# A change to a kernel

A Trainium2 kernel in Tile for eight cores. Each change is traced through the code before it is run; then its result is given, and at the end why.

## The inputs

From the reference program:

~~~python
D_MODEL = 1024
BATCH = 1
SEQ = 512
DEPTH = 1
HEAD_DIM = 64
MIX_WIDTH = D_MODEL
DIFF_VDIM = 2 * HEAD_DIM
DIFF_HEADS = (MIX_WIDTH // 2) // DIFF_VDIM
SB_HEADS = (MIX_WIDTH // 2) // HEAD_DIM
DIFF_QK = DIFF_HEADS * 2 * HEAD_DIM
DIFF_V = DIFF_HEADS * DIFF_VDIM
SB_W = SB_HEADS * HEAD_DIM
IN_COLS = 2 * DIFF_QK + DIFF_V + 3 * SB_W
Q_BLOCK = 128
N_GROUPS = 4
EXPERTS_PER_GROUP = 8
TOP_K_IN_GROUP = 2
D_EXPERT = 256
N_MOD = 6
EPS = 1e-6
kernel_name = "hymba_diff_stickbreak_hmoe_block"
_drawn_inputs = setup_float32
def setup_float32(seed: int = 0) -> dict:
    key = jax.random.key(0)
    ks = jax.random.split(key, 24)
    f32 = jnp.float32
    L, D, d = DEPTH, D_MODEL, HEAD_DIM
    G, E, F = N_GROUPS, EXPERTS_PER_GROUP, D_EXPERT
    nrm = lambda k, shape, s: jax.random.normal(k, shape, f32) * s
    return {
        "x": nrm(ks[0], (BATCH, SEQ, D), 1.0),
        "c": nrm(ks[1], (BATCH, D), 1.0),
        "w_ada": nrm(ks[2], (L, D, N_MOD * D), 0.5 * D ** -0.5),
        "b_ada": nrm(ks[3], (L, N_MOD * D), 0.02),
        "g_attn": 1.0 + nrm(ks[4], (L, D), 0.05),
        "w_in": nrm(ks[5], (L, D, IN_COLS), D ** -0.5),
        "q_norm_g": 1.0 + nrm(ks[6], (L, d), 0.05),
        "k_norm_g": 1.0 + nrm(ks[7], (L, d), 0.05),
        "lambda_q1": nrm(ks[8], (L, d), 0.1),
        "lambda_k1": nrm(ks[9], (L, d), 0.1),
        "lambda_q2": nrm(ks[10], (L, d), 0.1),
        "lambda_k2": nrm(ks[11], (L, d), 0.1),
        "diff_out_g": 1.0 + nrm(ks[12], (L, DIFF_VDIM), 0.05),
        "sb_out_g": 1.0 + nrm(ks[13], (L, d), 0.05),
        "w_out": nrm(ks[14], (L, MIX_WIDTH, D), MIX_WIDTH ** -0.5),
        "g_ffn": 1.0 + nrm(ks[15], (L, D), 0.05),
        "w_group": nrm(ks[16], (L, D, G), D ** -0.5),
        "b_group": nrm(ks[17], (L, G), 0.01),
        "w_erouter": nrm(ks[18], (L, G, D, E), D ** -0.5),
        "b_expert": nrm(ks[19], (L, G, E), 0.01),
        "w1": nrm(ks[20], (L, G, E, D, F), D ** -0.5),
        "w3": nrm(ks[21], (L, G, E, D, F), D ** -0.5),
        "w2": nrm(ks[22], (L, G, E, F, D), F ** -0.5),
    }
def setup_float32(seed=0):
    import zlib
    import numpy as np
    out = dict(_drawn_inputs(seed))
    spreads = {}
    factors = {'g_attn': 3.439,
     'q_norm_g': 6.832,
     'k_norm_g': 7.317,
     'lambda_q1': 4.368,
     'lambda_k1': 8.0,
     'lambda_q2': 8.0,
     'diff_out_g': 5.338,
     'sb_out_g': 4.548,
     'g_ffn': 3.164,
     'b_group': 8.0,
     'b_expert': 8.0}
    for name, (base, spread) in spreads.items():
        noise = np.random.default_rng([zlib.crc32(name.encode()), seed]).standard_normal(out[name].shape)
        drawn = base * np.exp(spread * noise) if base else spread * noise
        out[name] = __import__('jax').numpy.asarray(drawn.astype(out[name].dtype))
    for name, factor in factors.items():
        out[name] = (out[name] * factor).astype(out[name].dtype)
    return out
def setup_inputs():
    return {k: jnp.asarray(v).astype(jnp.bfloat16) for k, v in setup_float32(0).items()}
~~~

## The kernel

This version passes the check below.

~~~python
import numpy as np
import ml_dtypes
import concourse.bass as bass
from concourse import mybir
BF = mybir.dt.bfloat16
F32 = mybir.dt.float32
F32R = mybir.dt.float32r
AF = mybir.ActivationFunctionType
ALU = mybir.AluOpType
AX = mybir.AxisListType
GROUPS = [list(range(8))]
NEG = -1.0e30
EPS = 1e-6
CAP = 64
SYNC_DEP = mybir.DependencyInfo(mybir.DependencyClass.Sync, mybir.DependencyReason.DATA)
def input_shard_spec():
    e = (None, ("core_a", "core_b"), "hbm", None, None)
    return {"w1": e, "w3": e, "w2": e}
def _alibi():
    s = np.arange(512)
    t = np.zeros((8, 2, 512))
    for r in range(8):
        slope = 2.0 ** (-2.0 * (r // 2 + 1))
        t[r, 0] = slope * 128 * (s // 128)
        t[r, 1] = slope * (s % 128)
    return t.astype(ml_dtypes.bfloat16)
def kernel(tc, ins, outs):
    nc = tc.nc
    V, S, G, T, SP = nc.vector, nc.scalar, nc.gpsimd, nc.tensor, nc.sync
    pid = nc.partition_id()
    alibi_d = nc.inline_tensor(_alibi(), name="alibi_tab")
    with tc.sbuf_pool(name="sb", bufs=1) as P, tc.psum_pool(name="ps", bufs=7) as PP, tc.psum_pool(name="pw", bufs=1) as PW:
        pools = [P]
        def sb(name, shape, dt=F32):
            return pools[-1].tile(shape, dt, name=name)
        def keep(name, shape, dt=F32):
            return P.tile(shape, dt, name=name)
        def bank(name, dt=F32, n=512):
            return PP.tile([128, n], dt, name=name, tag="bank")
        warm_ps = PW.tile([128, 512], F32, name="warm_ps")
        def keep_warm(n):
            for _ in range(n):
                T.matmul(warm_ps[:], zerob[:, 0:128], warm_rhs[:], start=True, stop=True)
        def after(inst, earlier, why):
            tc.add_manual_dep(inst.ins, earlier.ins.name, SYNC_DEP, reason=why)
        def exchange(out_ap, in_ap, stream=None, **how):
            red = "reduce" in how
            with tc.collective(replica_groups=GROUPS, shared_ins=[in_ap] if red else [], shared_outs=[out_ap], sems=1, stream=stream) as cc:
                (recv,) = cc.sems
                inc = cc.remote_dma_broadcast_einops(out_ap, in_ap, remote_sem=recv, **how)
                cc.wait_inc(recv, inc, acquire=[out_ap], acquire_for_writing=[in_ap] if red else [])
        phase_a = tc.sbuf_pool(name="pa", bufs=1)
        pools.append(phase_a.__enter__())
        cin = keep("cin", [8, 128], BF)
        SP.dma_start(out=cin[:], in_=ins["c"].rearrange("o (k p) -> (o k) p", p=128))
        wada = ins["w_ada"][0]
        wada1 = sb("wada1", [128, 8, 256], BF)
        S.dma_start(out=wada1[:], in_=wada.rearrange("(k p) (j c) -> p k j c", p=128, c=256)[:, :, bass.ds(pid, 1), :].rearrange("p k o c -> p k (o c)"))
        rows = keep("rows", [96, 128], BF)
        V.memset(rows[:], 0.0)
        S.dma_start(out=rows[8:16, :], in_=ins["g_attn"].rearrange("o (k p) -> (o k) p", p=128))
        S.dma_start(out=rows[24:72, :], in_=ins["b_ada"].rearrange("o (k p) -> (o k) p", p=128))
        x = sb("x", [128, 4, 1024], BF)
        xsrc = ins["x"][0].rearrange("(b p) d -> p b d", p=128)
        SP.dma_start(out=x[:, 0:2, :], in_=xsrc[:, 0:2, :])
        SP.dma_start(out=x[:, 2:4, :], in_=xsrc[:, 2:4, :])
        SP.dma_start(out=rows[72:73, 0:64], in_=ins["q_norm_g"][:, :])
        SP.dma_start(out=rows[73:74, 0:64], in_=ins["k_norm_g"][:, :])
        W = sb("W", [128, 8, 448], BF)
        w64 = ins["w_in"][0].rearrange("(k p) (j c) -> p k j c", p=128, c=64)
        w128 = ins["w_in"][0].rearrange("(k p) (j c) -> p k j c", p=128, c=128)
        head = pid // 2
        def colchunk(view, idx):
            return view[:, :, bass.ds(idx, 1), :].rearrange("p k o c -> p k (o c)")
        wload = []
        for i, (c0, c1, view, idx) in enumerate((
            (0, 64, w64, pid + 8), (64, 128, w64, pid + 32), (128, 192, w64, pid), (192, 256, w64, pid + 24),
            (256, 384, w128, head + 8), (384, 448, w64, pid + 40),
        )):
            wload.append(SP.dma_start(out=W[:, :, c0:c1], in_=colchunk(view, idx)))
        onesf = keep("onesf", [128, 128])
        V.memset(onesf[:], 1.0)
        ones = keep("ones", [128, 128], BF)
        V.memset(ones[:], 1.0)
        ones_neg = keep("ones_neg", [128, 128], BF)
        V.memset(ones_neg[:], -1.0)
        zerob = keep("zerob", [128, 128], BF)
        V.memset(zerob[:], 0.0)
        warm_rhs = keep("warm_rhs", [128, 512], BF)
        V.memset(warm_rhs[:], 0.0)
        onesr = keep("onesr", [128, 2], F32R)
        V.tensor_copy(onesr[:], onesf[:, 0:2])
        mhalf = keep("mhalf", [128, 4])
        V.memset(mhalf[:], -0.5)
        epst = keep("epst", [128, 1])
        V.memset(epst[:], EPS)
        colscale = keep("colscale", [128, 1])
        V.memset(colscale[:], 1.0)
        V.memset(colscale[64:128, :], 0.125)
        rows2 = keep("rows2", [16, 128], BF)
        V.memset(rows2[:], 0.0)
        gvec = keep("gvec", [128, 1])
        V.memset(gvec[:], 1.0)
        dummy = keep("dummy", [1, 8])
        behind = []
        def made(name, src, fill, op, base, cm, step, dt=BF):
            t = keep(name, [128, 128], dt)
            inst = G.affine_select(out=t[:], in_=src[:], pattern=[[step, 128]], compare_op=op, fill=fill, base=base, channel_multiplier=cm)
            if behind:
                after(inst, behind[0], "GpSimd is free for the exchange")
            return t
        ident = made("ident", ones, 0.0, ALU.is_equal, 0, 1, -1)
        identf = made("identf", onesf, 0.0, ALU.is_equal, 0, 1, -1, F32)
        ordered = tc.manual_schedule(engines={mybir.EngineType.PE, mybir.EngineType.Activation, mybir.EngineType.DVE})
        ordered.__enter__()
        S.activation(dummy[:, 0:1], epst[0:1, :], AF.Silu)
        keep_warm(4)
        cT_ps = bank("cvec_ps", BF)
        T.transpose(cT_ps[:, 0:8], cin[:], ident[0:8, 0:8])
        sc_f = sb("sc_f", [128, 8])
        S.activation(sc_f[:], cT_ps[:, 0:8], AF.Silu)
        cs = sb("cs", [128, 8, 2], BF)
        V.tensor_copy(cs[:, :, 0], sc_f[:])
        V.tensor_tensor(cs[:, :, 1], sc_f[:], cs[:, :, 0], ALU.subtract)
        def ada(w, m_count, name):
            ps = bank(name + "_ps")
            for m in range(m_count):
                for k in range(8):
                    T.matmul(ps[:, 2 * m:2 * m + 2], w[:, k, m * 128:(m + 1) * 128], cs[:, k, :], start=(k == 0), stop=(k == 7))
            mine = sb(name + "_mine", [128, m_count])
            last = V.tensor_reduce(mine[:], ps[:, 0:2 * m_count].rearrange("p (m t) -> p m t", t=2), axis=AX.X, op=ALU.add)
            return mine, last
        keep_warm(4)
        m1, m1_inst = ada(wada1, 2, "ada1")
        keep_warm(2)
        mod1 = sb("mod1", [128, 8, 2])
        exchange(mod1[:], m1[:], repeat="R p f -> S p R f")
        for d in wload[2:]:
            after(d, m1_inst, "keep the queue short for the exchange")
        behind.append(m1_inst)
        mask_k = made("mask_k", zerob, NEG, ALU.is_gt, 0, -1, 1)
        tri_neg = made("tri_neg", ones_neg, 0.0, ALU.is_ge, 0, 1, -1)
        mask_q = made("mask_q", zerob, NEG, ALU.is_ge, 0, 1, -1)
        tri_lt = made("tri_lt", ones, 0.0, ALU.is_gt, 0, -1, 1)
        hsel = keep("hsel", [128, 2, 4, 16])
        behind_hsel = G.affine_select(out=hsel[:], in_=onesf[:].rearrange("p (a j q) -> p a j q", a=2, j=4), pattern=[[-16, 2], [-32, 4], [-1, 16]], compare_op=ALU.is_equal, fill=0.0, base=0, channel_multiplier=1)
        after(behind_hsel, m1_inst, "GpSimd is free for the exchange")
        psel = keep("psel", [128, 8, 16], BF)
        behind_psel = G.affine_select(out=psel[:], in_=ones[:].rearrange("p (r q) -> p r q", q=16), pattern=[[-16, 8], [-1, 16]], compare_op=ALU.is_equal, fill=0.0, base=0, channel_multiplier=1)
        after(behind_psel, m1_inst, "GpSimd is free for the exchange")
        psum16 = keep("psum16", [128, 16])
        V.tensor_reduce(psum16[:], psel[:].rearrange("p r q -> p q r"), axis=AX.X, op=ALU.add)
        rsum = keep("rsum", [128, 4, 64], BF)
        V.memset(rsum[:], 0.0)
        for b in range(4):
            G.tensor_copy(rsum[:, b, b * 16:(b + 1) * 16], psum16[:])
        iota1 = keep("iota1", [128, CAP], BF)
        G.iota(iota1[:], [[1, CAP]], base=1, channel_multiplier=0, allow_small_or_imprecise_dtypes=True)
        sel8f = keep("sel8f", [8, 8, 128])
        behind_sel8f = G.affine_select(out=sel8f[:], in_=onesf[0:8, 0:1].unsqueeze(2).to_broadcast([8, 8, 128]), pattern=[[-1, 8], [0, 128]], compare_op=ALU.is_equal, fill=0.0, base=0, channel_multiplier=1)
        after(behind_sel8f, m1_inst, "GpSimd is free for the exchange")
        wada2 = sb("wada2", [128, 8, 512], BF)
        SP.dma_start(out=wada2[:], in_=wada.rearrange("(k p) (j c) -> p k j c", p=128, c=512)[:, :, bass.ds(pid + 4, 1), :].rearrange("p k o c -> p k (o c)"))
        late = []
        al = keep("al", [2, 512], BF)
        late.append(SP.dma_start(out=al[:], in_=alibi_d[bass.ds(pid, 1), :, :].rearrange("o a s -> (o a) s")))
        lamr = keep("lamr", [1, 4, 64], BF)
        for j, nm in enumerate(("lambda_q1", "lambda_k1", "lambda_q2", "lambda_k2")):
            late.append(SP.dma_start(out=lamr[:, j, :], in_=ins[nm][:, :]))
        xo = keep("xo", [64, 1024], BF)
        xq = ins["x"][0].rearrange("(b q p) d -> q b p d", q=8, p=16)
        for b in range(4):
            late.append(SP.dma_start(out=xo[b * 16:(b + 1) * 16, :], in_=xq[bass.ds(pid, 1), b, :, :].rearrange("o p d -> (o p) d")))
        late.append(SP.dma_start(out=rows2[0:8, :], in_=ins["g_ffn"].rearrange("o (k p) -> (o k) p", p=128)))
        late.append(SP.dma_start(out=rows2[8:9, :], in_=ins["diff_out_g"][:, :]))
        late.append(SP.dma_start(out=rows2[9:10, 0:64], in_=ins["sb_out_g"][:, :]))
        late.append(SP.dma_start(out=rows2[9:10, 64:128], in_=ins["sb_out_g"][:, :]))
        brow = keep("brow", [1, 36], BF)
        late.append(SP.dma_start(out=brow[:, 0:4], in_=ins["b_group"][:, :]))
        late.append(SP.dma_start(out=brow[:, 4:36], in_=ins["b_expert"].rearrange("o g e -> o (g e)")))
        Wr = keep("Wr", [128, 8, 36], BF)
        late.append(SP.dma_start(out=Wr[:, :, 0:4], in_=ins["w_group"][0].rearrange("(k p) e -> p k e", p=128)))
        for g in range(4):
            late.append(SP.dma_start(out=Wr[:, :, 4 + 8 * g:12 + 8 * g], in_=ins["w_erouter"][0, g].rearrange("(k p) e -> p k e", p=128)))
        for d in late:
            after(d, m1_inst, "keep the queue short for the exchange")
        wout = keep("wout", [128, 8, 1024], BF)
        w1s = [keep(f"w1_{e}", [128, 8, 256], BF) for e in range(4)]
        w3s = [keep(f"w3_{e}", [128, 8, 256], BF) for e in range(4)]
        w2s = [keep(f"w2_{e}", [128, 2, 1024], BF) for e in range(4)]
        xT = sb("xT", [128, 8, 512], BF)
        junk = wada1[:, 0:4, :].rearrange("p k c -> p (k c)")
        junk2 = wada1[:, 4:8, :].rearrange("p k c -> p (k c)")
        ssq = sb("ssq", [128, 4])
        for hf in range(2):
            for kq in range(2):
                tp = bank("xT_ps", BF, 1024)
                for k in range(4):
                    for b in range(2):
                        T.transpose(tp[:, k * 256 + b * 128:k * 256 + (b + 1) * 128], x[:, hf * 2 + b, (kq * 4 + k) * 128:(kq * 4 + k + 1) * 128], ident[:])
                dst = xT[:, kq * 4:kq * 4 + 4, hf * 256:(hf + 1) * 256]
                src = tp[:].rearrange("p (k t) -> p k t", t=256)
                if kq:
                    S.copy(dst, src)
                else:
                    V.tensor_copy(dst, src)
        rT_ps = bank("rT_ps", BF)
        T.transpose(rT_ps[:, 0:96], rows[:], ident[0:96, 0:96])
        rT = keep("rT", [128, 96])
        V.tensor_copy(rT[:], rT_ps[:, 0:96])
        def over_rows(r, n):
            return r.unsqueeze(2).to_broadcast([128, r.shape[1], n])
        m1f = sb("m1f", [128, 16])
        V.tensor_tensor(m1f[:], mod1[:].rearrange("p r f -> p (r f)"), rT[:, 24:40], ALU.add)
        sh_a = m1f[:, 0:8]
        Ga = sb("Ga", [128, 8])
        V.scalar_tensor_tensor(Ga[:], m1f[:, 8:16], 1.0, rT[:, 8:16], op0=ALU.add, op1=ALU.mult)
        Wh = sb("Wh", [128, 8, 256], BF)
        Wl = sb("Wl", [128, 8, 256], BF)
        Wv = sb("Wv", [128, 8, 2, 192], BF)
        def modulated(hi, lo, src, k):
            S.activation(hi, src, AF.Copy, scale=Ga[:, k:k + 1])
            return V.scalar_tensor_tensor(lo, src, Ga[:, k:k + 1], hi, op0=ALU.mult, op1=ALU.subtract)
        def modulated_qk(g):
            cols = slice(g * 128, (g + 1) * 128)
            for k in range(8):
                modulated(Wh[:, k, cols], Wl[:, k, cols], W[:, k, cols], k)
        modulated_qk(0)
        for b in range(4):
            if b % 2 == 0:
                S.activation(junk, x[:, b, :], AF.Square, accum_out=ssq[:, b:b + 1])
            else:
                V.scalar_tensor_tensor(junk2, x[:, b, :], 1.0, x[:, b, :], op0=ALU.mult, op1=ALU.mult, accum_out=ssq[:, b:b + 1])
        rsx = keep("rsx", [128, 4])
        V.tensor_scalar(rsx[:], ssq[:], 1.0 / 1024, EPS, op0=ALU.mult, op1=ALU.add)
        G.tensor_tensor(rsx[:], rsx[:], mhalf[:], ALU.pow)
        diag = sb("diag", [128, 4, 128])
        G.tensor_tensor(diag[:], identf[:].unsqueeze(1).to_broadcast([128, 4, 128]), over_rows(rsx[:], 128), ALU.mult)
        shs = sb("shs", [128, 8, 2], BF)
        V.tensor_copy(shs[:, :, 0], sh_a)
        V.tensor_tensor(shs[:, :, 1], sh_a, shs[:, :, 0], ALU.subtract)
        modulated_qk(1)
        S.activation(dummy[:, 1:2], Wh[0:1, 7, 255:256], AF.Softplus)
        rbc_ps = bank("rbc_ps")
        rbc = sb("rbc", [128, 512])
        big = []
        for hf in range(2):
            big.append(SP.dma_start(out=wout[:, :, hf * 512:(hf + 1) * 512], in_=ins["w_out"][0].rearrange("(k p) d -> p k d", p=128)[:, :, hf * 512:(hf + 1) * 512]))
        for e in range(4):
            big.append(SP.dma_start(out=w1s[e][:], in_=ins["w1"][0, 0, e].rearrange("(k p) f -> p k f", p=128)))
            big.append(SP.dma_start(out=w3s[e][:], in_=ins["w3"][0, 0, e].rearrange("(k p) f -> p k f", p=128)))
        for e in range(4):
            big.append(SP.dma_start(out=w2s[e][:], in_=ins["w2"][0, 0, e].rearrange("(k p) f -> p k f", p=128)))
        qk_ps = [bank("qk_ps0"), bank("qk_ps1")]
        V.scalar_tensor_tensor(gvec[0:64, :], rT[0:64, 72:73], 0.125, rT[0:64, 73:74], op0=ALU.mult, op1=ALU.mult)
        bqk = [sb(f"bqk{g}", [128, 1]) for g in range(2)]
        qf = sb("qf", [128, 512])
        kf = sb("kf", [64, 512])
        kz = sb("kz", [128, 512])
        G.memset(kz[0:64, :], 0.0)
        kn = sb("kn", [128, 512])
        G.memset(kn[64:128, :], 0.0)
        rqk = [sb(f"rqk{g}", [128, 4]) for g in range(2)]
        raw = [sb(f"qk_raw{g}", [128, 512]) for g in range(2)]
        sq = [sb(f"qk_sq{g}", [64, 512], F32R) for g in range(2)]
        def project(g, ks):
            for k in ks:
                T.matmul(qk_ps[g][:], Wh[:, k, g * 128:(g + 1) * 128], xT[:, k, :], start=(k == 0), stop=False)
                T.matmul(qk_ps[g][:], Wl[:, k, g * 128:(g + 1) * 128], xT[:, k, :], start=False, stop=(k == 7))
        def bias(g):
            ps = bank("bias_ps")
            for k in range(8):
                T.matmul(ps[:, 0:2], W[:, k, g * 128:(g + 1) * 128], shs[:, k, :], start=(k == 0), stop=(k == 7))
            V.tensor_reduce(bqk[g][:], ps[:, 0:2], axis=AX.X, op=ALU.add)
            if g:
                V.tensor_scalar(bqk[1][:], bqk[1][:], colscale[:], None, op0=ALU.mult)
        def evac_qk(g):
            if g:
                V.scalar_tensor_tensor(raw[1][:], qk_ps[1][:], colscale[:], rbc[:], op0=ALU.mult, op1=ALU.mult)
                V.tensor_scalar(qf[:], raw[1][:], bqk[1][:], None, op0=ALU.add)
            else:
                V.tensor_tensor(raw[0][:], qk_ps[0][:], rbc[:], ALU.mult)
                V.tensor_scalar(kf[:], raw[0][0:64, :], bqk[0][0:64, :], gvec[0:64, :], op0=ALU.add, op1=ALU.mult)
                V.tensor_scalar(kz[64:128, :], raw[0][64:128, :], bqk[0][64:128, :], None, op0=ALU.add)
            S.activation(sq[g][:], raw[g][0:64, :], AF.Square, bias=bqk[g][0:64, :])
        def stats(g):
            ps = bank("ss_ps")
            for b in range(4):
                T.matmul(ps[:, 2 * b:2 * b + 2], sq[g][:, b * 128:(b + 1) * 128], onesr[0:64, :], start=True, stop=True)
            V.tensor_scalar(rqk[g][:], ps[:, 0:8:2], 1.0 / 64, EPS, op0=ALU.mult, op1=ALU.add)
            G.tensor_tensor(rqk[g][:], rqk[g][:], mhalf[:], ALU.pow)
        def modulated_v(ks):
            for k in ks:
                S.activation(Wv[:, k, 0, :], W[:, k, 256:448], AF.Copy, scale=Ga[:, k:k + 1])
        project(0, range(8))
        modulated_v(range(4))
        project(1, range(5))
        bias(0)
        bias(1)
        for b in range(4):
            T.matmul(rbc_ps[:, b * 128:(b + 1) * 128], onesf[:], diag[:, b, :], start=True, stop=True)
        S.copy(rbc[:], rbc_ps[:])
        evac_qk(0)
        project(1, range(5, 8))
        stats(0)
        modulated_v(range(4, 6))
        evac_qk(1)
        al_ps = bank("al_ps")
        T.matmul(al_ps[:], ones[0:2, :], al[:], start=True, stop=True)
        bv_ps = bank("bv_ps")
        for k in range(8):
            T.matmul(bv_ps[0:2, 0:192], shs[:, k, :], W[:, k, 256:448], start=(k == 0), stop=(k == 7))
        m2, m2_inst = ada(wada2, 4, "ada2")
        mod2 = keep("mod2", [128, 8, 4])
        exchange(mod2[:], m2[:], repeat="R p f -> S p R f")
        dg = sb("dg", [128, 4, 128])
        V.tensor_tensor(dg[:], identf[:].unsqueeze(1).to_broadcast([128, 4, 128]), over_rows(rqk[0][:], 128), ALU.mult)
        zt = [bank("z_ps0"), bank("z_ps1"), bank("z_ps2")]
        zreg = [zt[0][:, 0:512], zt[1][:, 0:384], zt[2][:, 0:256], zt[2][:, 256:384]]
        def z_scores(kb):
            T.matmul(zreg[kb], kz[:, kb * 128:(kb + 1) * 128], qf[:, kb * 128:512], start=(kb < 3), stop=True, skip_group_check=(kb == 3))
            T.matmul(zreg[kb][:, 0:128], ident[:], mask_k[:], start=False, stop=True, skip_group_check=True)
        z_scores(0)
        stats(1)
        z_scores(1)
        rk_ps = bank("rk_ps")
        for b in range(4):
            T.matmul(rk_ps[0:64, b * 128:(b + 1) * 128], onesf[:, 0:64], dg[:, b, :], start=True, stop=True)
        z_scores(2)
        z_scores(3)
        V.tensor_tensor(kn[0:64, :], kf[:], rk_ps[0:64, :], ALU.mult)
        alr = sb("alr", [128, 4, 128])
        alm = sb("alm", [128, 4, 128])
        V.tensor_copy(alr[:].rearrange("p b k -> p (b k)"), al_ps[:])
        G.tensor_tensor(alm[:], alr[:], mask_q[:].unsqueeze(1).to_broadcast([128, 4, 128]), ALU.add)
        bv2 = sb("bv2", [2, 192])
        V.tensor_copy(bv2[:], bv_ps[0:2, 0:192])
        spf, sph, spl = [], [], []
        for kb in range(4):
            f = sb(f"spf{kb}", [128, 512 - kb * 128])
            S.activation(f[:], zreg[kb], AF.Softplus)
            spf.append(f)
        modulated_v(range(6, 8))
        for k in range(8):
            V.scalar_tensor_tensor(Wv[:, k, 1, :], W[:, k, 256:448], Ga[:, k:k + 1], Wv[:, k, 0, :], op0=ALU.mult, op1=ALU.subtract)
        def split_sp(kb):
            w = 512 - kb * 128
            hi = sb(f"sph{kb}", [128, w], BF)
            lo = sb(f"spl{kb}", [128, w], BF)
            S.copy(hi[:], spf[kb][:])
            G.tensor_tensor(lo[:], spf[kb][:], hi[:], ALU.subtract)
            sph.append(hi)
            spl.append(lo)
        lp = keep("lp", [1, 2, 64])
        V.tensor_tensor(lp[:], lamr[:, 0:4:2, :], lamr[:, 1:4:2, :], ALU.mult)
        lsum = keep("lsum", [1, 2])
        V.tensor_reduce(lsum[:], lp[:], axis=AX.X, op=ALU.add)
        S.activation(lsum[:], lsum[:], AF.Exp)
        nl = keep("nl", [1, 1])
        order = (3, 2, 1, 0)
        s_ps = {}
        for qb in order:
            w = (qb + 1) * 128
            s_ps[qb] = bank("s_ps")
            T.matmul(s_ps[qb][:, 0:w], qf[:, qb * 128:w], kn[:, 0:w], start=True, stop=True)
        prs, rls = {}, {}
        def softmax(qb):
            w = (qb + 1) * 128
            ps = s_ps[qb]
            s_ = sb(f"s{qb}", [128, w])
            rq = rqk[1][:, qb:qb + 1]
            if qb:
                V.scalar_tensor_tensor(s_[:, 0:qb * 128], ps[:, 0:qb * 128], rq, alr[:, 0:qb, :].rearrange("p b k -> p (b k)"), op0=ALU.mult, op1=ALU.add)
            V.scalar_tensor_tensor(s_[:, qb * 128:w], ps[:, qb * 128:w], rq, alm[:, qb, :], op0=ALU.mult, op1=ALU.add)
            nm = sb(f"nm{qb}", [128, 1])
            V.tensor_reduce(nm[:], s_[:], axis=AX.X, op=ALU.max, negate=True)
            pr = sb(f"pr{qb}", [128, w])
            l = sb(f"l{qb}", [128, 1])
            S.activation(pr[:], s_[:], AF.Exp, bias=nm[:], accum_out=l[:])
            prs[qb], rls[qb] = pr, l
        softmax(3)
        split_sp(0)
        softmax(2)
        split_sp(1)
        vv = sb("vv", [128, 4, 192])
        bvb = sb("bvb", [128, 192])
        bvb_ps = bank("bvb_ps")
        T.matmul(bvb_ps[:, 0:192], onesf[0:2, :], bv2[:], start=True, stop=True)
        V.tensor_copy(bvb[:], bvb_ps[:, 0:192])
        def values(b):
            ps = bank("v_ps")
            for k in range(8):
                T.matmul(ps[:, 0:384], xT[:, k, b * 128:(b + 1) * 128], Wv[:, k, :, :].rearrange("p t f -> p (t f)"), start=(k == 0), stop=(k == 7))
            V.scalar_tensor_tensor(vv[:, b, :], ps[:, 0:192], rsx[:, b:b + 1], bvb[:], op0=ALU.mult, op1=ALU.add)
            V.scalar_tensor_tensor(vv[:, b, :], ps[:, 192:384], rsx[:, b:b + 1], vv[:, b, :], op0=ALU.mult, op1=ALU.add)
        values(0)
        softmax(1)
        split_sp(2)
        softmax(0)
        split_sp(3)
        for b in (1, 2, 3):
            values(b)
        V.tensor_tensor(nl[:], lsum[:, 1:2], lsum[:, 0:1], ALU.subtract)
        V.tensor_scalar(nl[:], nl[:], -0.2, None, op0=ALU.add)
        def tri(kb):
            w = 512 - kb * 128
            for k2 in range(kb, 4):
                o = (k2 - kb) * 128
                lhs = tri_neg if k2 == kb else ones_neg
                T.matmul(zreg[kb][:, o:w], lhs[:], sph[k2][:, 0:w - o], start=False, stop=True, skip_group_check=True)
                T.matmul(zreg[kb][:, o:w], lhs[:], spl[k2][:, 0:w - o], start=False, stop=True, skip_group_check=True)
        ctx = sb("ctx", [128, 4, 192])
        aT, pTs = [None] * 4, [None] * 4
        def prob_t(qb):
            w = (qb + 1) * 128
            tps = bank("pt_ps")
            for kb in range(qb + 1):
                T.transpose(tps[:, kb * 128:(kb + 1) * 128], prs[qb][:, kb * 128:(kb + 1) * 128], identf[:])
            pT = sb(f"pT{qb}", [128, w])
            V.tensor_copy(pT[:], tps[:, 0:w])
            pTs[qb] = pT
            V.reciprocal(rls[qb][:], rls[qb][:])
        def diff_out(qb):
            po = bank("po_ps")
            for kb in range(qb + 1):
                T.matmul(po[:, 0:128], pTs[qb][:, kb * 128:(kb + 1) * 128], vv[:, kb, 0:128], start=(kb == 0), stop=(kb == qb))
            V.tensor_scalar(ctx[:, qb, 0:128], po[:, 0:128], rls[qb][:], None, op0=ALU.mult)
        def weights(kb):
            a = sb(f"aT{kb}", [128, 512 - kb * 128])
            S.activation(a[:], zreg[kb], AF.Exp)
            aT[kb] = a
        prob_t(3)
        tri(0)
        weights(0)
        prob_t(2)
        tri(1)
        weights(1)
        prob_t(1)
        prob_t(0)
        tri(2)
        tri(3)
        weights(2)
        weights(3)
        for qb in order:
            diff_out(qb)
        S.activation(dummy[:, 3:4], aT[3][0:1, 0:1], AF.Sqrt)
        r2_ps = bank("r2_ps", BF)
        T.transpose(r2_ps[:, 0:16], rows2[:], ident[0:16, 0:16])
        rT2 = keep("rT2", [128, 16])
        V.tensor_copy(rT2[:], r2_ps[:, 0:16])
        gd8 = keep("gd8", [128, 1])
        V.tensor_scalar(gd8[:], rT2[:, 8:9], 0.8, None, op0=ALU.mult)
        nlb_ps = bank("nlb_ps")
        T.matmul(nlb_ps[:, 0:1], onesf[0:1, :], nl[:], start=True, stop=True)
        nlb = keep("nlb", [128, 1])
        V.tensor_copy(nlb[:], nlb_ps[:, 0:1])
        comb = keep("comb", [128, 64])
        V.scalar_tensor_tensor(comb[:], hsel[:, 1, :, :].rearrange("p j q -> p (j q)"), nlb[:], hsel[:, 0, :, :].rearrange("p j q -> p (j q)"), op0=ALU.mult, op1=ALU.add)
        pob = bank("pob_ps")
        for qb in range(4):
            for kb in range(qb + 1):
                o = (qb - kb) * 128
                T.matmul(pob[:, qb * 64:(qb + 1) * 64], aT[kb][:, o:o + 128], vv[:, kb, 128:192], start=(kb == 0), stop=(kb == qb))
        V.tensor_copy(ctx[:, :, 128:192], pob[:, 0:256].rearrange("p (b f) -> p b f", f=64))
        cat = keep("cat", [128, 4, 192])
        exchange(cat[:], ctx[:], rearrange="R (S p) b f -> S (R p) b f", sizes=dict(p=16))
        m2f = keep("m2f", [128, 32])
        V.tensor_tensor(m2f[:], mod2[:].rearrange("p r f -> p (r f)"), rT[:, 40:72], ALU.add)
        gt_a, sh_f, gt_f = m2f[:, 0:8], m2f[:, 8:16], m2f[:, 24:32]
        Gf = keep("Gf", [128, 8])
        V.scalar_tensor_tensor(Gf[:], m2f[:, 16:24], 1.0, rT2[:, 0:8], op0=ALU.add, op1=ALU.mult)
        Wrf = keep("Wrf", [128, 8, 36])
        G.tensor_copy(Wrf[:], Wr[:])
        Wrg = keep("Wrg", [128, 8, 36])
        G.tensor_tensor(Wrg[:], Wrf[:], Gf[:].unsqueeze(2).to_broadcast([128, 8, 36]), ALU.mult)
        browf = keep("browf", [1, 36])
        G.tensor_copy(browf[:], brow[:])
        lc_ps = bank("lc_ps")
        for k in range(8):
            T.matmul(lc_ps[0:1, 0:36], sh_f[:, k:k + 1], Wrf[:, k, :], start=(k == 0), stop=(k == 7))
        V.tensor_tensor(browf[:], browf[:], lc_ps[0:1, 0:36], ALU.add)
        lcb_ps = bank("lcb_ps")
        T.matmul(lcb_ps[0:64, 0:36], onesf[0:1, 0:64], browf[:], start=True, stop=True)
        lcb = keep("lcb", [64, 36])
        V.tensor_copy(lcb[:], lcb_ps[0:64, 0:36])
        xoT = keep("xoT", [128, 8, 64])
        tp = bank("xoT_ps", BF)
        for k in range(8):
            T.transpose(tp[:, k * 64:(k + 1) * 64], xo[:, k * 128:(k + 1) * 128], ident[0:64, 0:64])
        V.tensor_copy(xoT[:].rearrange("p k t -> p (k t)"), tp[:])
        gf_ps = bank("gf_ps")
        T.transpose(gf_ps[0:8, 0:128], gt_f, identf[:])
        gfr = keep("gfr", [8, 128])
        V.tensor_copy(gfr[:], gf_ps[0:8, 0:128])
        pools.pop()
        phase_a.__exit__(None, None, None)
        phase_b = tc.sbuf_pool(name="pb", bufs=1, reuse_waits="tile")
        pools.append(phase_b.__enter__())
        keep_warm(2)
        dT_ps = bank("dT_ps")
        for b in range(4):
            T.matmul(dT_ps[:, b * 64:(b + 1) * 64], cat[:, b, 0:128], comb[:], start=True, stop=True)
        gft = keep("gft", [128, 1024])
        gft_ps = [bank("gft_ps") for _ in range(2)]
        def gate(hf):
            for j in range(4):
                T.matmul(gft_ps[hf][:, j * 128:(j + 1) * 128], sel8f[:, hf * 4 + j, :], gfr[:], start=True, stop=True)
        gate(0)
        nst = sb("nst", [128, 4])
        nsd = sb("nsd", [128, 4])
        for b in range(4):
            bj = sb(f"bj{b}", [128, 64])
            V.scalar_tensor_tensor(bj[:], cat[:, b, 128:192], 1.0, cat[:, b, 128:192], op0=ALU.mult, op1=ALU.mult, accum_out=nst[:, b:b + 1])
        dsq = sb("dsq", [128, 256], F32R)
        S.activation(dsq[:], dT_ps[:, 0:256], AF.Square)
        S.activation(nst[:], nst[:], AF.Sqrt, scale=1.0 / 64, bias=epst[:])
        V.reciprocal(nst[:], nst[:])
        st2_ps = bank("st2_ps")
        for c_ in range(2):
            T.matmul(st2_ps[:, 2 * c_:2 * c_ + 2], dsq[:, c_ * 128:(c_ + 1) * 128], onesr[:], start=True, stop=True)
        gate(1)
        S.activation(nsd[:], st2_ps[:, 0:4], AF.Sqrt, scale=1.0 / 128, bias=epst[:])
        srs = sb("srs", [128, 4, 128])
        hs2 = hsel[:].rearrange("p a j q -> p (a j q)")
        for b in (0, 1):
            S.activation(srs[:, b, :], hs2, AF.Copy, scale=nst[:, b:b + 1])
        for b in (2, 3):
            G.tensor_scalar(srs[:, b, :], hs2, nst[:, b:b + 1], None, op0=ALU.mult)
        V.reciprocal(nsd[:], nsd[:])
        ddg = sb("ddg", [128, 2, 128])
        for c_ in range(2):
            V.tensor_scalar(ddg[:, c_, :], identf[:], nsd[:, 2 * c_:2 * c_ + 1], None, op0=ALU.mult)
        dTs = sb("dTs", [128, 256])
        V.tensor_scalar(dTs[:], dT_ps[:, 0:256], gd8[:], None, op0=ALU.mult)
        sT2_ps = bank("sT2_ps")
        def sb_transpose(b):
            for a_ in range(2):
                T.matmul(sT2_ps[a_ * 64:(a_ + 1) * 64, b * 64:(b + 1) * 64], cat[:, b, 128:192], srs[:, b, a_ * 64:(a_ + 1) * 64], start=True, stop=True)
        db_ps = bank("db_ps")
        for c_ in range(2):
            T.matmul(db_ps[:, c_ * 128:(c_ + 1) * 128], onesf[:], ddg[:, c_, :], start=True, stop=True)
        for b in range(4):
            sb_transpose(b)
        ch = sb("ch", [128, 2, 256], BF)
        cl = sb("cl", [128, 2, 256], BF)
        def chunk(t, j):
            return t[:, j // 4, :].rearrange("f (b i p) -> f b i p", b=4, i=4)[:, :, j % 4, :]
        dn = sb("dn", [128, 256])
        V.tensor_tensor(dn[:], dTs[:], db_ps[:, 0:256], ALU.mult)
        S.activation(ch[:, 0, :], dn[:], AF.Copy)
        S.activation(ch[:, 1, :], sT2_ps[:, 0:256], AF.Copy, scale=rT2[:, 9:10])
        V.tensor_tensor(cl[:, 0, :], dn[:], ch[:, 0, :], ALU.subtract)
        V.scalar_tensor_tensor(cl[:, 1, :], sT2_ps[:, 0:256], rT2[:, 9:10], ch[:, 1, :], op0=ALU.mult, op1=ALU.subtract)
        for hf in range(2):
            S.copy(gft[:, hf * 512:(hf + 1) * 512], gft_ps[hf][:])
        x1 = sb("x1", [128, 8, 64])
        x1b = sb("x1b", [128, 8, 64], BF)
        x1q = sb("x1q", [128, 8, 64], F32R)
        lg_ps = bank("lg_ps")
        sx_ps = bank("sx_ps")
        for dc in range(8):
            ps = bank("wo_ps")
            for i, j in enumerate(range(8)):
                T.matmul(ps[:, 0:64], wout[:, j, dc * 128:(dc + 1) * 128], chunk(ch, j), start=(i == 0), stop=False)
                T.matmul(ps[:, 0:64], wout[:, j, dc * 128:(dc + 1) * 128], chunk(cl, j), start=False, stop=(i == 7))
            V.scalar_tensor_tensor(x1[:, dc, :], ps[:, 0:64], gt_a[:, dc:dc + 1], xoT[:, dc, :], op0=ALU.mult, op1=ALU.add)
            S.activation(x1q[:, dc, :], x1[:, dc, :], AF.Square)
            G.tensor_copy(x1b[:, dc, :], x1[:, dc, :])
        for dc in range(8):
            T.matmul(lg_ps[0:64, 0:36], x1[:, dc, :], Wrg[:, dc, :], start=(dc == 0), stop=(dc == 7))
        for dc in range(8):
            T.matmul(sx_ps[0:64, 0:2], x1q[:, dc, :], onesr[:], start=(dc == 0), stop=(dc == 7))
        rs1 = sb("rs1", [64, 1])
        S.activation(rs1[:], sx_ps[0:64, 0:1], AF.Sqrt, scale=1.0 / 1024, bias=epst[0:64, :])
        V.reciprocal(rs1[:], rs1[:])
        lg = sb("lg", [64, 36])
        V.scalar_tensor_tensor(lg[:], lg_ps[0:64, 0:36], rs1[:], lcb[:], op0=ALU.mult, op1=ALU.add)
        LG = sb("LG", [128, 4, 36])
        exchange(LG[:], lg[:], stream="logits", repeat="R (b p) f -> S (R p) b f", sizes=dict(b=4, p=16))
        tps = []
        for hf in range(2):
            tp = bank("x1t_ps", BF)
            for j in range(4):
                T.transpose(tp[0:64, j * 128:(j + 1) * 128], x1b[:, hf * 4 + j, :], ident[:])
            tps.append(tp)
        pay = sb("pay", [64, 2, 512], BF)
        H = [sb(f"H{hf}", [128, 4, 512], BF) for hf in range(2)]
        S.activation(pay[:, 0, :], tps[0][0:64, :], AF.Copy, scale=rs1[:])
        exchange(H[0][:], pay[:, 0, :], stream="h0", repeat="R (b p) f -> S (R p) b f", sizes=dict(b=4, p=16))
        V.tensor_scalar(pay[:, 1, :], tps[1][0:64, :], rs1[:], None, op0=ALU.mult)
        exchange(H[1][:], pay[:, 1, :], stream="h1", repeat="R (b p) f -> S (R p) b f", sizes=dict(b=4, p=16))
        S.activation(dummy[:, 4:5], rs1[0:1, :], AF.Exp)
        gl = LG[:, :, 0:4]
        gm = sb("gm", [128, 4])
        V.tensor_reduce(gm[:], gl, axis=AX.X, op=ALU.max)
        gd = sb("gd", [128, 4, 4])
        V.tensor_tensor(gd[:], gl, over_rows(gm[:], 4), ALU.subtract)
        ge = sb("ge", [128, 4, 4])
        S.activation(ge[:], gd[:], AF.Exp)
        gdm = sb("gdm", [128, 4, 4])
        V.tensor_scalar(gdm[:], gd[:], -NEG, None, op0=ALU.mult)
        em = sb("em", [128, 4, 32])
        V.tensor_tensor(em[:].rearrange("p b (g e) -> p b g e", e=8), LG[:, :, 4:36].rearrange("p b (g e) -> p b g e", e=8), gdm[:].unsqueeze(3).to_broadcast([128, 4, 4, 8]), ALU.add)
        own = sb("own", [128, 4, 4])
        V.tensor_copy(own[:], em[:, :, bass.ds(pid * 4, 4)])
        t8 = sb("t8", [128, 4, 8])
        for b in range(4):
            V.max(t8[:, b, :], em[:, b, :])
        mk = sb("mk", [128, 4, 4], BF)
        V.tensor_tensor(mk[:], own[:], t8[:, :, 1:2].to_broadcast([128, 4, 4]), ALU.is_ge)
        keep_warm(8)
        pos_ps = bank("pos_ps")
        for b in range(4):
            for b2 in range(b):
                T.matmul(pos_ps[:, b * 4:b * 4 + 4], ones[:], mk[:, b2, :], start=(b2 == 0), stop=False)
            T.matmul(pos_ps[:, b * 4:b * 4 + 4], tri_lt[:], mk[:, b, :], start=(b == 0), stop=True)
        keep_warm(5)
        post = sb("post", [128, 4, 4], BF)
        V.scalar_tensor_tensor(post[:].rearrange("p b e -> p (b e)"), pos_ps[:, 0:16], 1.0, mk[:].rearrange("p b e -> p (b e)"), op0=ALU.add, op1=ALU.mult)
        Sel = sb("Sel", [128, 4, 4, CAP], BF)
        for hf in range(2):
            V.tensor_tensor(Sel[:, 2 * hf:2 * hf + 2, :, :].rearrange("p b e c -> p (b e) c"), iota1[:].unsqueeze(1).to_broadcast([128, 8, CAP]), post[:, 2 * hf:2 * hf + 2, :].rearrange("p b e -> p (b e)").unsqueeze(2).to_broadcast([128, 8, CAP]), ALU.is_equal)
        gsum = sb("gsum", [128, 4])
        V.tensor_reduce(gsum[:], ge[:], axis=AX.X, op=ALU.add)
        e2 = sb("e2", [128, 4])
        V.tensor_tensor(e2[:], t8[:, :, 1], t8[:, :, 0], ALU.subtract)
        S.activation(e2[:], e2[:], AF.Exp)
        wa = sb("wa", [128, 4])
        V.scalar_tensor_tensor(wa[:], e2[:], 1.0, gsum[:], op0=ALU.add, op1=ALU.mult)
        V.reciprocal(wa[:], wa[:])
        wb = sb("wb", [128, 4])
        V.tensor_tensor(wb[:], wa[:], e2[:], ALU.mult)
        V.tensor_tensor(wa[:], wa[:], wb[:], ALU.subtract)
        cw = sb("cw", [128, 4, 4])
        V.tensor_tensor(cw[:], own[:], t8[:, :, 0:1].to_broadcast([128, 4, 4]), ALU.is_equal)
        V.tensor_tensor(cw[:], cw[:], over_rows(wa[:], 4), ALU.mult)
        V.tensor_tensor(cw[:], cw[:], over_rows(wb[:], 4), ALU.add)
        SelW = sb("SelW", [128, 4, 4, CAP], BF)
        for b in range(4):
            G.tensor_tensor(SelW[:, b, :, :], Sel[:, b, :, :], cw[:, b, :].unsqueeze(2).to_broadcast([128, 4, CAP]), ALU.mult)
        S.activation(dummy[:, 5:6], e2[0:1, 0:1], AF.Silu)
        hs = sb("hs", [128, 8, 4 * CAP], BF)
        f1_ps = [bank("f1_ps0"), bank("f1_ps1")]
        def gather(dc):
            ps = bank("hs_ps")
            for b in range(4):
                T.matmul(ps[:, 0:256], H[dc // 4][:, b, (dc % 4) * 128:(dc % 4 + 1) * 128], Sel[:, b, :, :].rearrange("p e c -> p (e c)"), start=(b == 0), stop=(b == 3))
            if dc % 2:
                S.activation(hs[:, dc, :], ps[:, 0:256], AF.Identity, scale=Gf[:, dc:dc + 1], bias=sh_f[:, dc:dc + 1])
            else:
                V.tensor_scalar(hs[:, dc, :], ps[:, 0:256], Gf[:, dc:dc + 1], sh_f[:, dc:dc + 1], op0=ALU.mult, op1=ALU.add)
        def ffn1(k):
            for e in range(4):
                for i, wt in enumerate((w1s[e], w3s[e])):
                    for f in range(2):
                        o = (e * 2 + f) * 64
                        first = k == 0 and e == 0 and f == 0
                        T.matmul(f1_ps[i][:, o:o + 64], wt[:, k, f * 128:(f + 1) * 128], hs[:, k, e * CAP:(e + 1) * CAP], start=first, stop=(k == 7), skip_group_check=True)
        gather(0)
        gather(1)
        for dc in range(2, 8):
            gather(dc)
            ffn1(dc - 2)
        sT = sb("sT", [128, 2, 512], BF)
        sT_ps = bank("sT_ps", BF, 1024)
        for pr_ in range(2):
            for b in range(4):
                T.transpose(sT_ps[:, pr_ * 512 + b * 128:pr_ * 512 + (b + 1) * 128], SelW[:, b, 2 * pr_:2 * pr_ + 2, :].rearrange("p e c -> p (e c)"), ident[:])
        V.tensor_copy(sT[:].rearrange("p a t -> p (a t)"), sT_ps[:])
        ffn1(6)
        ffn1(7)
        hg = sb("hg", [128, 4, 2 * CAP], BF)
        sl = sb("sl", [128, 512])
        for pr_ in range(2):
            c = slice(pr_ * 256, (pr_ + 1) * 256)
            S.activation(sl[:, c], f1_ps[0][:, c], AF.Silu)
            V.tensor_tensor(hg[:, 2 * pr_:2 * pr_ + 2, :].rearrange("p e c -> p (e c)"), sl[:, c], f1_ps[1][:, c], ALU.mult)
        op_ps = bank("op_ps")
        for hf in range(2):
            for j in range(4):
                T.matmul(op_ps[hf * 64:(hf + 1) * 64, j * 128:(j + 1) * 128], x1[:, hf * 4 + j, :], identf[:], start=(j == 0), stop=True, skip_group_check=(j > 0))
        ye = sb("ye", [128, 2, 1024], BF)
        yp = [sb(f"yp{hf}", [128, 4, 512], BF) for hf in range(2)]
        yr = [sb(f"yr{hf}", [128, 4, 512], BF) for hf in range(2)]
        ot = sb("ot", [128, 512], BF)
        of = [sb(f"of{hf}", [128, 4, 512], BF) for hf in range(2)]
        def ffn2(hf):
            c0, c1 = hf * 512, (hf + 1) * 512
            for pr_ in range(2):
                ps = bank("f2_ps")
                for e2_ in range(2):
                    e = pr_ * 2 + e2_
                    for f in range(2):
                        T.matmul(ps[e2_ * 64:(e2_ + 1) * 64, :], hg[:, e, f * CAP:(f + 1) * CAP], w2s[e][:, f, c0:c1], start=(f == 0), stop=(f == 1))
                V.tensor_tensor(ye[:, pr_, c0:c1], ps[:], gft[:, c0:c1], ALU.mult)
        def scatter(hf):
            c0, c1 = hf * 512, (hf + 1) * 512
            for b in range(4):
                ps = bank("sc_ps")
                for pr_ in range(2):
                    T.matmul(ps[:], sT[:, pr_, b * 128:(b + 1) * 128], ye[:, pr_, c0:c1], start=(pr_ == 0), stop=(pr_ == 1))
                if b == 1:
                    V.tensor_copy(yp[hf][:, b, :], ps[:])
                else:
                    S.copy(yp[hf][:, b, :], ps[:])
        def output(hf):
            r = slice(hf * 64, (hf + 1) * 64)
            for b in range(4):
                T.matmul(op_ps[r, :], rsum[:, b, :], yr[hf][:, b, :], start=False, stop=True, skip_group_check=True)
            if hf:
                S.copy(ot[r, :], op_ps[r, :])
            else:
                V.tensor_copy(ot[r, :], op_ps[r, :])
            exchange(of[hf][:], ot[r, :], stream=f"o{hf}", repeat="R (b p) f -> S (R p) b f", sizes=dict(b=4, p=16))
            SP.dma_start(out=outs[0][0].rearrange("(b p) d -> p b d", p=128)[:, :, hf * 512:(hf + 1) * 512], in_=of[hf][:])
        ffn2(0)
        scatter(0)
        ffn2(1)
        exchange(yr[0][:], yp[0][:], stream="y0", rearrange="R (S p) b f -> S (R p) b f", sizes=dict(p=16))
        scatter(1)
        exchange(yr[1][:], yp[1][:], stream="y1", rearrange="R (S p) b f -> S (R p) b f", sizes=dict(p=16))
        output(0)
        output(1)
        ordered.__exit__(None, None, None)
        phase_b.__exit__(None, None, None)
~~~

## The check

Each version is built for the chip and then run in the instruction-level simulator with its race detector on. The run must end, and the outputs must be finite and agree with the reference within bounds. A version can fail by a data race, a semaphore race, a deadlock, NaN or inf, wrong values, a read of memory that it has not written, or a refusal by the build. The simulator fills memory that was never written with NaN and refuses most reads of bytes that still belong to an earlier tile. Tile gives a tile its slot at its first write; tiles of one tag take their slots in the order in which the code first writes them, while other ready work may be reordered; a deadlock over slots is found when the kernel is built.

## Change 1, to the kernel above

~~~diff
--- before.py
+++ after.py
@@ -251,6 +251,8 @@
             big.append(SP.dma_start(out=w3s[e][:], in_=ins["w3"][0, 0, e].rearrange("(k p) f -> p k f", p=128)))
         for e in range(4):
             big.append(SP.dma_start(out=w2s[e][:], in_=ins["w2"][0, 0, e].rearrange("(k p) f -> p k f", p=128)))
+        for d in big:
+            after(d, m1_inst, "keep the queue short for the exchange")
         qk_ps = [bank("qk_ps0"), bank("qk_ps1")]
         V.scalar_tensor_tensor(gvec[0:64, :], rT[0:64, 72:73], 0.125, rT[0:64, 73:74], op0=ALU.mult, op1=ALU.mult)
         bqk = [sb(f"bqk{g}", [128, 1]) for g in range(2)]
@@ -300,29 +302,31 @@
         for b in range(4):
             T.matmul(rbc_ps[:, b * 128:(b + 1) * 128], onesf[:], diag[:, b, :], start=True, stop=True)
         S.copy(rbc[:], rbc_ps[:])
+        lp = keep("lp", [1, 2, 64])
+        V.tensor_tensor(lp[:], lamr[:, 0:4:2, :], lamr[:, 1:4:2, :], ALU.mult)
+        lsum = keep("lsum", [1, 2])
+        V.tensor_reduce(lsum[:], lp[:], axis=AX.X, op=ALU.add)
         evac_qk(0)
         project(1, range(5, 8))
         stats(0)
-        modulated_v(range(4, 6))
+        modulated_v(range(4, 8))
         evac_qk(1)
-        al_ps = bank("al_ps")
-        T.matmul(al_ps[:], ones[0:2, :], al[:], start=True, stop=True)
-        bv_ps = bank("bv_ps")
-        for k in range(8):
-            T.matmul(bv_ps[0:2, 0:192], shs[:, k, :], W[:, k, 256:448], start=(k == 0), stop=(k == 7))
-        m2, m2_inst = ada(wada2, 4, "ada2")
-        mod2 = keep("mod2", [128, 8, 4])
-        exchange(mod2[:], m2[:], repeat="R p f -> S p R f")
         dg = sb("dg", [128, 4, 128])
         V.tensor_tensor(dg[:], identf[:].unsqueeze(1).to_broadcast([128, 4, 128]), over_rows(rqk[0][:], 128), ALU.mult)
+        def low_v(ks):
+            for k in ks:
+                V.scalar_tensor_tensor(Wv[:, k, 1, :], W[:, k, 256:448], Ga[:, k:k + 1], Wv[:, k, 0, :], op0=ALU.mult, op1=ALU.subtract)
+        low_v(range(6))
         zt = [bank("z_ps0"), bank("z_ps1"), bank("z_ps2")]
         zreg = [zt[0][:, 0:512], zt[1][:, 0:384], zt[2][:, 0:256], zt[2][:, 256:384]]
         def z_scores(kb):
             T.matmul(zreg[kb], kz[:, kb * 128:(kb + 1) * 128], qf[:, kb * 128:512], start=(kb < 3), stop=True, skip_group_check=(kb == 3))
             T.matmul(zreg[kb][:, 0:128], ident[:], mask_k[:], start=False, stop=True, skip_group_check=True)
+        al_ps = bank("al_ps")
+        T.matmul(al_ps[:], ones[0:2, :], al[:], start=True, stop=True)
         z_scores(0)
+        z_scores(1)
         stats(1)
-        z_scores(1)
         rk_ps = bank("rk_ps")
         for b in range(4):
             T.matmul(rk_ps[0:64, b * 128:(b + 1) * 128], onesf[:, 0:64], dg[:, b, :], start=True, stop=True)
@@ -333,16 +337,12 @@
         alm = sb("alm", [128, 4, 128])
         V.tensor_copy(alr[:].rearrange("p b k -> p (b k)"), al_ps[:])
         G.tensor_tensor(alm[:], alr[:], mask_q[:].unsqueeze(1).to_broadcast([128, 4, 128]), ALU.add)
-        bv2 = sb("bv2", [2, 192])
-        V.tensor_copy(bv2[:], bv_ps[0:2, 0:192])
         spf, sph, spl = [], [], []
         for kb in range(4):
             f = sb(f"spf{kb}", [128, 512 - kb * 128])
             S.activation(f[:], zreg[kb], AF.Softplus)
             spf.append(f)
-        modulated_v(range(6, 8))
-        for k in range(8):
-            V.scalar_tensor_tensor(Wv[:, k, 1, :], W[:, k, 256:448], Ga[:, k:k + 1], Wv[:, k, 0, :], op0=ALU.mult, op1=ALU.subtract)
+        low_v(range(6, 8))
         def split_sp(kb):
             w = 512 - kb * 128
             hi = sb(f"sph{kb}", [128, w], BF)
@@ -351,10 +351,6 @@
             G.tensor_tensor(lo[:], spf[kb][:], hi[:], ALU.subtract)
             sph.append(hi)
             spl.append(lo)
-        lp = keep("lp", [1, 2, 64])
-        V.tensor_tensor(lp[:], lamr[:, 0:4:2, :], lamr[:, 1:4:2, :], ALU.mult)
-        lsum = keep("lsum", [1, 2])
-        V.tensor_reduce(lsum[:], lp[:], axis=AX.X, op=ALU.add)
         S.activation(lsum[:], lsum[:], AF.Exp)
         nl = keep("nl", [1, 1])
         order = (3, 2, 1, 0)
@@ -363,6 +359,14 @@
             w = (qb + 1) * 128
             s_ps[qb] = bank("s_ps")
             T.matmul(s_ps[qb][:, 0:w], qf[:, qb * 128:w], kn[:, 0:w], start=True, stop=True)
+        bv_ps = bank("bv_ps")
+        for k in range(8):
+            T.matmul(bv_ps[0:2, 0:192], shs[:, k, :], W[:, k, 256:448], start=(k == 0), stop=(k == 7))
+        m2, m2_inst = ada(wada2, 4, "ada2")
+        mod2 = keep("mod2", [128, 8, 4])
+        exchange(mod2[:], m2[:], repeat="R p f -> S p R f")
+        bv2 = sb("bv2", [2, 192])
+        V.tensor_copy(bv2[:], bv_ps[0:2, 0:192])
         prs, rls = {}, {}
         def softmax(qb):
             w = (qb + 1) * 128
@@ -500,12 +504,7 @@
         dT_ps = bank("dT_ps")
         for b in range(4):
             T.matmul(dT_ps[:, b * 64:(b + 1) * 64], cat[:, b, 0:128], comb[:], start=True, stop=True)
-        gft = keep("gft", [128, 1024])
-        gft_ps = [bank("gft_ps") for _ in range(2)]
-        def gate(hf):
-            for j in range(4):
-                T.matmul(gft_ps[hf][:, j * 128:(j + 1) * 128], sel8f[:, hf * 4 + j, :], gfr[:], start=True, stop=True)
-        gate(0)
+        keep_warm(2)
         nst = sb("nst", [128, 4])
         nsd = sb("nsd", [128, 4])
         for b in range(4):
@@ -518,7 +517,7 @@
         st2_ps = bank("st2_ps")
         for c_ in range(2):
             T.matmul(st2_ps[:, 2 * c_:2 * c_ + 2], dsq[:, c_ * 128:(c_ + 1) * 128], onesr[:], start=True, stop=True)
-        gate(1)
+        keep_warm(2)
         S.activation(nsd[:], st2_ps[:, 0:4], AF.Sqrt, scale=1.0 / 128, bias=epst[:])
         srs = sb("srs", [128, 4, 128])
         hs2 = hsel[:].rearrange("p a j q -> p (a j q)")
@@ -551,8 +550,6 @@
         S.activation(ch[:, 1, :], sT2_ps[:, 0:256], AF.Copy, scale=rT2[:, 9:10])
         V.tensor_tensor(cl[:, 0, :], dn[:], ch[:, 0, :], ALU.subtract)
         V.scalar_tensor_tensor(cl[:, 1, :], sT2_ps[:, 0:256], rT2[:, 9:10], ch[:, 1, :], op0=ALU.mult, op1=ALU.subtract)
-        for hf in range(2):
-            S.copy(gft[:, hf * 512:(hf + 1) * 512], gft_ps[hf][:])
         x1 = sb("x1", [128, 8, 64])
         x1b = sb("x1b", [128, 8, 64], BF)
         x1q = sb("x1q", [128, 8, 64], F32R)
@@ -577,6 +574,11 @@
         V.scalar_tensor_tensor(lg[:], lg_ps[0:64, 0:36], rs1[:], lcb[:], op0=ALU.mult, op1=ALU.add)
         LG = sb("LG", [128, 4, 36])
         exchange(LG[:], lg[:], stream="logits", repeat="R (b p) f -> S (R p) b f", sizes=dict(b=4, p=16))
+        gft = keep("gft", [128, 1024])
+        gft_ps = [bank("gft_ps") for _ in range(2)]
+        def gate(hf):
+            for j in range(4):
+                T.matmul(gft_ps[hf][:, j * 128:(j + 1) * 128], sel8f[:, hf * 4 + j, :], gfr[:], start=True, stop=True)
         tps = []
         for hf in range(2):
             tp = bank("x1t_ps", BF)
@@ -608,7 +610,9 @@
             V.max(t8[:, b, :], em[:, b, :])
         mk = sb("mk", [128, 4, 4], BF)
         V.tensor_tensor(mk[:], own[:], t8[:, :, 1:2].to_broadcast([128, 4, 4]), ALU.is_ge)
-        keep_warm(8)
+        gate(0)
+        gate(1)
+        keep_warm(3)
         pos_ps = bank("pos_ps")
         for b in range(4):
             for b2 in range(b):
@@ -661,6 +665,9 @@
         for dc in range(2, 8):
             gather(dc)
             ffn1(dc - 2)
+            if dc in (3, 5):
+                c = slice(dc // 4 * 512, dc // 4 * 512 + 512)
+                S.copy(gft[:, c], gft_ps[dc // 4][:])
         sT = sb("sT", [128, 2, 512], BF)
         sT_ps = bank("sT_ps", BF, 1024)
         for pr_ in range(2):
~~~

### Trace

1. Hunks in order.
   - a: `after(d, m1_inst, ...)` is added for the 10 `big` DMAs.
   - b: `lp`/`lsum` move up on DVE. `modulated_v(range(4, 8))` replaces `(4, 6)`. The blocks for `al_ps`, `bv_ps`, `ada2` and `mod2` leave this place. `low_v(range(6))` is new. `al_ps` now comes after the `zt` calls, and `z_scores(1)` goes before `stats(1)`.
   - c: the `bv2` copy leaves, and `low_v(range(6, 8))` replaces the tail of the old loop.
   - d: the old `lp`/`lsum` lines are removed.
   - e: after the four `s_ps` matmuls come `bv_ps`, `ada(wada2, 4, "ada2")`, the `mod2` exchange and the `bv2` copy, all before any `softmax`.
   - f: `gate(0)` and `gate(1)` become `keep_warm(2)`, and the `gft` copies go.
   - g: `gft`, `gft_ps` and `gate` are redefined after the logits exchange. The gates run before `pos_ps`, with `keep_warm(3)` after. The copies to `gft` happen at dc 3 and 5.
   - The tag "bank" has 7 slots; `warm_ps` sits in another pool.

2. Hunk a. Does the new edge close a cycle? `m1_inst` is the DVE reduce of `ada1`. It depends on `wada1`, `cs` and `cin`, and none of those comes from a `big` DMA. The edge points only from `m1_inst` to the loads, so no loop forms.

3. Hunk b, new reads. `low_v(range(6))` reads `Wv[:, k, 0, :]` for k = 0..5. The writers are `modulated_v(range(4))` and `modulated_v(range(4, 8))`, both earlier in the code on ScalarE. `low_v(range(6, 8))` reads k = 6, 7, written by the same call. `W` and `Ga` are written long before. `lp` reads `lamr`, whose four loads are in `late` and wait only on `m1_inst`. `lsum` is reduced before `S.activation(lsum...)`. Every read has an earlier writer under its own name.

4. Hunk b, banks. First writes on TensorE run: `qk_ps0`, `qk_ps1`, `bias_ps` twice, `rbc_ps`, `ss_ps`(0), `al_ps`, `z_ps0`, `z_ps1`, `ss_ps`(1), `rk_ps`, `z_ps2`. By `al_ps`, five older tiles can be freed by DVE or ScalarE lines written before it: the `bias` reduces, `S.copy(rbc...)`, and the reads in `evac_qk(0)`, `stats(0)` and `evac_qk(1)`. At the widest point the new tiles are al, z0, z1, ss, rk and z2, which is 6 of 7. `ss_ps`(1) is read by the DVE `tensor_scalar` in `stats(1)`, `rk_ps` by the `kn` line, `al_ps` by the `alr` copy. Six fit, and these three come free.

5. Hunk e, banks. The next first writes are `s_ps[3]`, `s_ps[2]`, `s_ps[1]`, `s_ps[0]`, then `bv_ps`, then `ada2_ps`. How long do the z tiles live? `zreg` is read by Softplus, written by `tri(kb)`, and read again by `weights(kb)` with `AF.Exp`. All `tri` and `weights` calls come after the softmaxes, so z0, z1 and z2 keep three slots throughout. The four `s_ps` tiles take the other four:

   | tile | slots held so far |
   |---|---|
   | z0, z1, z2 | 3 |
   | s3 | 4 |
   | s2 | 5 |
   | s1 | 6 |
   | s0 | 7 |
   | `bv_ps` | would need an 8th |

6. Who can free one of the seven before `bv_ps`? The readers of `s_ps[qb]` are the `V.scalar_tensor_tensor` lines inside `softmax(qb)`. The first call, `softmax(3)`, stands after the `bv2` copy in code order. The z tiles need `tri` and `weights`, which stand later still. Might the softmax reads run on DVE ahead of the inserted lines? The code holds TensorE, ScalarE and DVE in `tc.manual_schedule(engines={...})`, entered before and left at the end, so these DVE lines keep code order: the `ada2` reduce (inside `ada`), then `V.tensor_copy(bv2[:], bv_ps[0:2, 0:192])`, then `softmax(3)`.

7. The chain is therefore closed. The first `bv_ps` matmul waits for a slot. A slot waits for the `softmax(3)` reads of `s_ps[3]`. Those stand behind the `ada2` reduce and the `bv2` copy on DVE. The `bv2` copy waits for `bv_ps` to be written. The reduce also waits for `ada2_ps`, whose matmuls stand behind `bv_ps` on TensorE. Could `bv_ps` take its slot sooner than s0? Tiles of one tag are first written in code order, and `bv_ps` is coded after all four `s_ps`. Calling `bank(...)` earlier or later makes no difference, since the slot comes at the first write.

8. The old order as a comparison. There `bv_ps` and `ada2_ps` were written before z0, and the `ada2` reduce and `bv2` copy needed no softmax. After s0 the next new bank was `bvb_ps`, coded after `softmax(3)` and `softmax(2)`, so two slots could return. The move removed exactly that order.

9. Hunks f and g. `gft` comes from `keep`, so it stays valid through phase b. It is written at dc 3 (columns 0:512) and dc 5 (columns 512:1024), before `ffn2(0)` reads it. `3 // 4` is 0 and `5 // 4` is 1, matching `gft_ps[0]` and `gft_ps[1]`. `gfr` and `sel8f` have earlier writers. For banks, two gate tiles plus two `f1_ps` leave three for `pos_ps` and the rotating `hs_ps`. `pos_ps` is read by `post`, and each `hs_ps` by its own copy inside `gather`, so the rotation proceeds. `keep_warm` writes only `warm_ps`. Each `S.copy` reads a full bank written by four completed matmuls. No second stop appears here.

10. Weighing. One fault is found, and it lies on every schedule permitted by the manual order: seven slots held, with the only releases behind the consumers of the eighth tile. Nothing unordered or unwritten is met before it. The forecast is a deadlock over the "bank" slots at `bv_ps`, reported when the kernel is built.

Verdict before the run: it deadlocks (chance of passing: 3 in 100).

### Result

The version deadlocked.

~~~text
concourse.bass_interp.DeadlockException: Deadlock detected!
Tile bv_ps_548 (needed by I-549, InstMatmult from kernel.py::364) is waiting for a slot of tag 'bank' of pool 'ps' (bufs=7); all of that tag's slots are held by s_ps_540, s_ps_542, s_ps_544, s_ps_546, z_ps0_498, z_ps1_499, z_ps2_500.
If the tiles on a line above must be live at the same time, raise bufs= for their tag or give some of them another tag.
Core 0, ins I-550, InstMatmult from kernel.py::364 deadlocked waiting for instruction I-549, InstMatmult from kernel.py::364 to start in instruction I-550
Core 0, ins I-551, InstMatmult from kernel.py::364 deadlocked waiting for instruction I-550, InstMatmult from kernel.py::364 to start in instruction I-551
Core 0, ins I-558, InstMatmult from kernel.py::129 deadlocked waiting for instruction I-556, InstMatmult from kernel.py::364 to start in instruction I-558
Core 0, ins I-558, InstMatmult from kernel.py::129 deadlocked waiting for instruction I-549, InstMatmult from kernel.py::364 to start in instruction I-558
Core 0, ins I-559, InstMatmult from kernel.py::129 deadlocked waiting for instruction I-558, InstMatmult from kernels/tile_own_e
~~~

## Trying a fix

Step 7 found this: `bv_ps_548` (I-549) needs an eighth bank while four `s_ps` and three z tiles hold `bufs=7`. The printed message is cut after I-558. The `bv_ps`/`ada2` block must precede the `s_ps` loop; its DVE readers already precede `softmax(3)`.

~~~diff
--- before.py
+++ after.py
@@ -354,10 +354,4 @@
         S.activation(lsum[:], lsum[:], AF.Exp)
         nl = keep("nl", [1, 1])
-        order = (3, 2, 1, 0)
-        s_ps = {}
-        for qb in order:
-            w = (qb + 1) * 128
-            s_ps[qb] = bank("s_ps")
-            T.matmul(s_ps[qb][:, 0:w], qf[:, qb * 128:w], kn[:, 0:w], start=True, stop=True)
         bv_ps = bank("bv_ps")
         for k in range(8):
@@ -368,4 +362,10 @@
         bv2 = sb("bv2", [2, 192])
         V.tensor_copy(bv2[:], bv_ps[0:2, 0:192])
+        order = (3, 2, 1, 0)
+        s_ps = {}
+        for qb in order:
+            w = (qb + 1) * 128
+            s_ps[qb] = bank("s_ps")
+            T.matmul(s_ps[qb][:, 0:w], qf[:, qb * 128:w], kn[:, 0:w], start=True, stop=True)
         prs, rls = {}, {}
         def softmax(qb):
~~~

Three z tiles, `bv_ps`, `ada2_ps`, s3 and s2 make seven. The `ada2` reduce and the `bv2` copy then free the two slots for s1 and s0, and neither waits for a score. `bvb_ps` still follows `softmax(3)`. SBUF totals do not change. The deadlock may have hidden a fault in the moved gates, but two gate banks, two `f1_ps` and the rotating `hs_ps` fit, so the remaining risk is small. Chance of passing: 90 in 100.

The patched version passed the check.

The run confirms that putting the block ahead of the `s_ps` loop cures the deadlock and that no second fault fails this check; the patched version was not run on a chip. The move of the block behind the z scores is kept. What is given up is its place behind the score matmuls, which now follow `bv_ps` and `ada2` on TensorE. Behind `softmax(3)` and `softmax(2)`, which return two slots, is another possible place. So "must precede the `s_ps` loop" above is too strict: the block needs a place where two slots, for `bv_ps` and `ada2_ps`, can come free without its own readers.

## Why change 1 failed

The check's text gives the rule that tiles of one tag take their slots at their first writes, in code order. It follows that the build deadlocks when live tiles fill every slot and every read that would free one stands, on an engine held in code order, behind a reader of the tile that waits for the slot. The change put the first writes of `bv_ps` and `ada2_ps` behind all four `s_ps` tiles and left their DVE readers ahead of `softmax(3)`. Before the change the `bv_ps` and `ada2_ps` banks, and in code order their DVE readers too, came ahead of every `s_ps` tile.

On a chip. The build stops while the instructions are being ordered, so no program exists and nothing reaches a chip.

The trace in hindsight. The forecast was right, and steps 5 to 7 decided it.

Step 4 is false where it says "By `al_ps`, five older tiles can be freed". Six tiles of its list precede `al_ps` (`qk_ps0`, `qk_ps1`, two `bias_ps`, `rbc_ps`, `ss_ps`), and all six have readers written before `al_ps`: both `qk_ps` in `evac_qk`, two `bias_ps` in the reduces, `rbc_ps` in `S.copy`, `ss_ps` in `stats(0)`. The right value is six. Step 1 is false where it counts 10 `big` DMAs: two for `wout` and four each for `w1s`, `w3s` and `w2s` make 14. The forecast turned on neither number.

The deadlock bears out the answer of step 6, that the softmax reads do not run ahead of the inserted lines. The patched version leaves the code of step 9 as it is, and passes.

To carry over. When a block that allocates tiles moves under a manual engine order, count the live tiles of its tag at each of its first writes. Where they fill every slot, check that a slot can be freed without waiting, directly or through engine order, for that first write or its consumers.
